# A change to a kernel

A Trainium2 kernel in raw Bass. Each change is traced through the code before it is run; then its result is given, and at the end why.

## The inputs

From the reference program:

~~~python
D_MODEL = 1024
BATCH = 1
SEQ = 512
DEPTH = 1
GRID_W = 64
CTX_LEN = 256
N_HEADS = 16
Q_RANK = 256
KV_RANK = 128
NOPE_DIM = 64
ROPE_DIM = 32
V_DIM = 64
ROPE_THETA = 10000.0
Q_BLOCK = 128
ATTN_SCALE = (NOPE_DIM + ROPE_DIM) ** -0.5
CONV_CH = D_MODEL
CONV_WIDTH = 31
CONV_HALF = CONV_WIDTH // 2
P_HEADS = 8
N_KEYS = 128
N_EXPERTS = N_KEYS * N_KEYS
P_DK = 256
P_TOPK = 16
P_CHUNK = 128
EPS = 1e-6
OFF_Q = 0
OFF_KV = Q_RANK
OFF_CONV = Q_RANK + KV_RANK + ROPE_DIM
OFF_GATE = OFF_CONV + 2 * CONV_CH
N_IN = OFF_GATE + 2 * D_MODEL
DEPTH_2 = 2
N_MIXERS = 2
N_A = (DEPTH_2 + 1) // 2
N_B = DEPTH_2 // 2
A_HEADS = 16
A_QK_DIM = 64
A_V_DIM = 64
A_KV_RANK = 256
IDX_HEADS = 8
IDX_DIM = 64
TOPK_MAX = 256
A_SPLITS = [A_HEADS * A_QK_DIM,
            A_HEADS * A_QK_DIM + A_KV_RANK,
            A_HEADS * A_QK_DIM + A_KV_RANK + IDX_HEADS * IDX_DIM,
            A_HEADS * A_QK_DIM + A_KV_RANK + IDX_HEADS * IDX_DIM + IDX_DIM]
A_IN = A_SPLITS[-1] + IDX_HEADS
def setup_inputs(seed=0):
    out = dict(first_inputs(seed))
    for name, value in second_inputs(seed + 1).items():
        if name != "x":
            out[name + "_2"] = value
    return out
def setup_inputs(seed=0):
    import zlib
    import numpy as np
    out = dict(_drawn_inputs(seed))
    spreads = {}
    factors = {'ctx': 3.555,
     'norm1_g': 5.769,
     'q_norm_g': 8.0,
     'kv_norm_g': 8.0,
     'conv_b': 6.969,
     'conv_ln_g': 5.741,
     'conv_ln_b': 8.0,
     'ada_b_2': 3.517,
     'a_kv_norm_2': 8.0,
     'b_subln_2': 8.0}
    for name, (base, spread) in spreads.items():
        noise = np.random.default_rng([zlib.crc32(name.encode()), seed]).standard_normal(out[name].shape)
        drawn = base * np.exp(spread * noise) if base else spread * noise
        out[name] = __import__('jax').numpy.asarray(drawn.astype(out[name].dtype))
    for name, factor in factors.items():
        out[name] = (out[name] * factor).astype(out[name].dtype)
    return out
~~~

## The kernel

This version passes the check below. Parts that the changes do not touch are left out, as marked.

~~~python
from contextlib import ExitStack
import numpy as np
import concourse.bass as bass
from concourse import mybir
F32 = mybir.dt.float32
F32R = mybir.dt.float32r
U32 = mybir.dt.uint32
ACT = mybir.ActivationFunctionType
ALU = mybir.AluOpType
AX = mybir.AxisListType
P = 128
D = 1024
# ... lines 13 to 28 left out
GB = ND // 32
GI = GB // 2
NORM_TILES = 78
IDX_H = 8
SEL = 128
FF = 4096
EPS1, EPS2 = 1e-6, 1e-5
NEG = -1e30
LOWEST = -3.0e38
TAKEN = -1.0e38
SCALE1 = float(QK) ** -0.5
SCALE2 = 64.0 ** -0.5
IW_SCALE = float(IDX_H) ** -0.5 * 64.0 ** -0.5
ALPHA = 4.0 ** 0.25
LAM_INIT = 0.8 - 0.6 * float(np.exp(-0.3))
BUCKETS = 32
GRID_W = 64
RING = 4
AHEAD = 3
BLOCKS = 8 * PAIRS
EARLY_CONV = 5 * (CONV_W + 1)
R_IN = 0
R_CONV = 1
R_GATE = R_CONV + 4
R_MLA = R_GATE + 4
R_WO = R_MLA + 2
R_PW = R_WO + 2
R_OUT = R_PW + 2
R_PQ = R_OUT + 2
R_UP = R_PQ + 10
R_G = R_UP + 6
R_F = R_G + GI + 1
R_DSA_IN = R_F + 45
R_DSA = R_DSA_IN + 2
R_AWO = R_DSA + 4
R_MLP1 = R_AWO + 2
R_DIFF = R_MLP1 + 16
R_BWO = R_DIFF + 6
R_MLP2 = R_BWO + 2
ROUNDS = R_MLP2 + 16
CHUNK_ROUNDS = NK // RING
EARLY = 13 + GI
LATE = CHUNK_ROUNDS - EARLY
CHUNKS = RING * CHUNK_ROUNDS
FUSED = RING * LATE
LAG = 2
STEPS = FUSED + CHUNKS
MOD_UP = 16
MODX_N = 32 + 96
MLA_MODS = 24
# ... lines 79 to 84 stand in the diff
for _name, _n in [("c", 8 * 4), ("b_mod", 48), ("ada_b", 96), ("norm1_g", 8), ("norm2_g", 8),
                  ("q_norm_g", 2), ("kv_norm_g", 1), ("conv_w", 8 * CONV_W), ("conv_b", 8),
                  ("conv_ln_g", 8), ("conv_ln_b", 8), ("final_g", 8), ("ln_g", 32), ("ln_b", 32),
                  ("a_kv_norm", 2), ("b_subln", 1)]:
    _cols[_name] = _at
    _at += _n
PACK = _at
BIAS_Z = 640
HALF = 4
ORDER = [("up", n) for n in range(LAG)]
for _n in range(CHUNKS):
    if _n + LAG < FUSED:
        ORDER.append(("up", _n + LAG))
    ORDER.append(("down", _n))
UP_AT = {n: i for i, (kind, n) in enumerate(ORDER) if kind == "up"}
DOWN_AT = {n: i for i, (kind, n) in enumerate(ORDER) if kind == "down"}
DOT_FUSED = 86
DOT_AT = {**{4 + k * (2 * FUSED - 4) // DOT_FUSED: k for k in range(DOT_FUSED)},
          **{2 * FUSED + k * (STEPS - 2 * FUSED - 4) // (NS - DOT_FUSED): DOT_FUSED + k
             for k in range(NS - DOT_FUSED)}}
DOT_STEP = {k: i for i, k in DOT_AT.items()}
UV_RING = 6
def weigh_step(n):
    return 2 if n < 2 else 2 * n if n < FUSED else max(2 * FUSED - 1, n + 2 * FUSED - FUSED - 2)
WEIGH_AT = {}
for _n in range(CHUNKS):
    WEIGH_AT.setdefault(weigh_step(_n), []).append(_n)
def low_step(n):
    if n == 0:
        return 2
    if n < FUSED - 1:
        return 2 * n + 1
    return weigh_step(n) if n <= FUSED else n + FUSED - 1
LOW_AT = {}
for _n in range(CHUNKS):
    LOW_AT.setdefault(low_step(_n), []).append(_n)
def build(nc, w_all, w_mods, w_modr, c_rows, x_t, ctx_t, pack, trig, trig_q, sub_keys, rel_bias, bias_hot, b_lambda, w_uv, out):
    gates_dram = nc.dram_tensor("gates_scratch", [16, P, T], F32).ap()
    peer_gate_dram = nc.dram_tensor("peer_gate_scratch", [P, CHUNK_ROUNDS, GB, P], F32).ap()
    act_dram = nc.dram_tensor("act_scratch", [EARLY, P, RING, ND], F32).ap()
    bias_row_dram = nc.dram_tensor("bias_row_scratch", [HEADS, P, BIAS_Z], F32)
    bias_rows = bias_row_dram.ap()
    crow_dram = nc.dram_tensor("crow_scratch", [1, D], F32)
    with ExitStack() as ctx:
        def sem(name):
            return ctx.enter_context(nc.semaphore(name))
        base = (nc.sbuf_base + 127) // 128 * 128
        def at(kb, name, shape, dt=F32):
            return nc.alloc_sbuf_tensor_at(name, shape, dt, offset=base + int(kb * 1024))
        raw = [at(4 * j, f"raw{j}", [P, 8, P]) for j in range(RING)]
# ... lines 135 to 137 left out
        mod_two = [at(125.5 + 50 + 8 * x, f"mod_two{x}", [P, 2, D]) for x in range(2)]
# ... lines 139 to 151 left out
        MODX = at(123.625, "MODX", [P, MODX_N])
        MOD2 = MODX[:, 32:MODX_N]
# ... lines 154 to 219 left out
        UV = [at(kb, f"UV{j}", [P, 2 * D]) for j, kb in enumerate((112, 48, S + 50, S + 58, S + 70, 104))]
        Z = [at(S + 4 * b, f"Z{b}", [P, D]) for b in range(NB)]
        crow2 = at(S + 78, "crow2", [P, D])
        crow3 = at(108, "crow3", [P, D])
        crow1 = at(S + 8, "crow1", [P, D])
# ... lines 225 to 272 left out
        hi_done, lo_done, unit_done = sem("hi_done"), sem("lo_done"), sem("unit_done")
        mod_landed = [sem(f"mod_landed{j}") for j in range(2)]
        up_in = [sem(f"up_in{q}") for q in range(4)]
        mod_rows, mod_copied, mod_ready = sem("mod_rows"), sem("mod_copied"), sem("mod_ready")
        modx_used = sem("modx_used")
# ... lines 278 to 280 left out
        met = {n: sem(f"met_{n}") for n in ("pe", "act", "dve")}
# ... lines 282 to 377 left out
        def act_squares(act, tl, src, n, w, ready=None):
# ... lines 379 to 392 left out
        def pe_sums(pe, tl, n, w, b=4):
            for k in range(n):
                pe_sum(pe, tl, k, n, w, b)
        def pe_sum(pe, tl, k, n, w, b=4, other=False):
# ... lines 397 to 416 left out
        def act_root(act, tl, n, w, e, b=4):
# ... lines 418 to 423 left out
        def dve_rinv(dve, tl, w, inv=rinv):
# ... lines 425 to 428 left out
        def dve_scale(dve, tl, src, k, w, inv=rinv):
# ... lines 430 to 439 left out
        def dve_scaled(dve, tl, src, n, w, hi=None, lo=None, inv=rinv):
# ... lines 441 to 446 left out
        def act_affine(act, tl, n, w, func, a, b, hi=None, dst=None, k0=0):
# ... lines 448 to 465 left out
        def pe_mean(pe, tl, src, k, b=5):
# ... lines 467 to 470 left out
        def dve_centre(dve, tl, src, b=5):
# ... lines 472 to 510 left out
        def pe_known(pe, tl, k, b):
            pe.wait_ge(x_made, tl["made"] + k + 1)
            ins = fold4(b, xk(k), k == 0, k == HALF - 1)
            if k == HALF - 1:
                ins.then_inc(sums_done, 1)
        def pe_about(pe, tl, b):
            pe.wait_ge(centred, tl["cen"] + 1)
            unfold4(b, t_sb[0][:, 0:P]).then_inc(sums_done, 1)
        def pe_square(pe, tl, k):
            if k == 0:
                pe.wait_ge(root_done, tl["root"])
                tl["root"] += 1
            pe.wait_ge(sq_done, tl["sq"] + 1)
            fold4(4, sq[tl["sq"] % 2], k == 0, k == KC - 1).then_inc(sums_done if k == KC - 1 else sq_used, 1)
            tl["sq"] += 1
        def pe_rest(pe, tl, k, b, final):
            if k < final:
                pe.wait_ge(centred, tl["cen"] + k + 2)
            else:
                pe.wait_ge(x_made, tl["made"] + k + 1)
            ins = fold4(b, xk(k), k == HALF, k == KC - 1)
            if k == KC - 1:
                ins.then_inc(sums_done, 1)
        def pe_spread(pe, tl, final, about, inverse):
            pe.wait_ge(centred, tl["cen"] + final + 2)
            unfold4(about, rinv[:, 0:P], sq_used).then_inc(sums_done, 1)
            pe.wait_ge(rinv_done, tl["root"])
            unfold4(inverse, rinv[:, 3 * P:4 * P]).then_inc(sums_done, 1)
            tl["cen"] += final + 3 + KC
            tl["made"] += KC
        def pe_dense8(pe, r0, pairs, tl, heads):
            made = tl["made"]
            pe_pair(pe, r0, 0, pairs, lambda k: pe.wait_ge(heads, k + 1))
            for n in range(2, 6):
                if n >= 4:
                    pe.wait_ge(x_made, made + n - 3)
                pe_unit(pe, r0 + n // 4, n % 4, n % 4, pairs).then_inc(unit_done, 1)
                pe_known(pe, tl, n - 2, 5)
            pe.wait_ge(x_made, made + 3)
            pe_split(pe, r0 + 1, 2, 2, pairs, lambda: pe_about(pe, tl, 6))
            for k in (0, 1):
                pe_square(pe, tl, k)
            def squares23():
                for k in (2, 3):
                    pe_square(pe, tl, k)
            pe.wait_ge(x_made, made + 4)
            pe_split(pe, r0 + 1, 3, 3, pairs, squares23)
            for k in range(HALF, KC):
                pe_rest(pe, tl, k, 5, 6)
                pe_square(pe, tl, k)
# ... lines 561 to 567 stand in the diff
        def _(sp):
            def weights(r, j):
                sp.wait_ge(lo_done, RING * r + j + 1 - RING)
                sp.dma_start(raw[j][:].rearrange("p a b -> p (a b)"),
                             w_all[r * RING + j]).then_inc(landed[j], 16)
            sp.dma_start(pk[:], pack).then_inc(consts_in, 16)
            sp.dma_start(X[:], x_t).then_inc(x_in, 16)
            for q in range(4):
                sp.dma_start(mod_up[q][:].rearrange("p a x -> p (a x)"), w_mods[q]).then_inc(up_in[q], 16)
            for j in range(RING):
                sp.dma_start(raw[j][:].rearrange("p a b -> p (a b)"), w_all[j]).then_inc(landed[j], 16)
                if j == 1:
                    sp.dma_start(CX[:], ctx_t).then_inc(ctx_in, 16)
            sp.dma_start(trig_sb[:], trig).then_inc(trig_in, 16)
            sp.dma_start(trig2[:], trig_q).then_inc(trig_in, 16)
# ... lines 583 to 588 stand in the diff
                weights(1, j)
            sp.wait_ge(norm_lo, 2 * KC)
            sp.dma_start(crow[:], bass.AP(c_rows.tensor, 0, [[0, P], [1, D]])).then_inc(crow_in, 16)
            with sp.Fori(2, R_MLA + 1) as r:
                for j in range(RING):
                    weights(r, j)
            for u in range(RING, 4 * RING):
                weights(R_MLA + u // RING, u % RING)
                for n in range(max(3 * (u - 6), 2), min(3 * (u - 5), MLA_MODS)):
                    modulation(n, n % 2)
                if u == 14:
                    for x in range(2):
                        modulation(MLA_MODS + x, x)
            for j in range(RING):
                for n in range(MLA_MODS + 2 + 2 * j, min(MLA_MODS + 4 + 2 * j, WO_MODS)):
                    modulation(n, n % 2)
                weights(R_PW, j)
            sp.wait_ge(unit_done, RING * R_WO)
            for x in range(2):
                modulation(WO_MODS + x, x)
            n = WO_MODS + 2
# ... lines 610 to 636 stand in the diff
            for j in range(3):
                weights(R_MLP1 + 1, j)
            sp.wait_ge(unit_done, RING * R_MLP1)
            for x in range(2):
                modulation(MLP_MODS + x, x)
            n = MLP_MODS + 2
            for u in range(64):
                weights(R_MLP1 + (u + 7) // RING, (u + 7) % RING)
                if mlp_mod(u) and n < MODX_N:
                    modulation(n, n % 2)
                    n += 1
            weights(R_DIFF + 1, 3)
            with sp.Fori(R_DIFF + 2, ROUNDS + 1) as r:
                for j in range(RING):
                    weights(r, j)
            for k in range(KC):
                sp.wait_ge(norm_f, NORM_TILES - KC + k + 1)
                sp.dma_start(out[:, k, :], X[:, k, :]).then_inc(out_done, 16)
            sp.wait_ge(out_done, 16 * KC)
        @block.gpsimd
        def _(pool):
            g = nc.gpsimd
            g.memset(cvec[:], 0.0).then_inc(cvec_zero, 1)
            g.memset(ones[:], 1.0)
            g.memset(ident[:], 0.0)
            g.memset(eps[:, 0:1], EPS1)
            g.memset(eps[:, 1:2], EPS2)
            g.memset(ypad[:], 0.0)
            g.iota(iota[:], pattern=[[1, P]], base=0, channel_multiplier=0,
                   allow_small_or_imprecise_dtypes=True)
            pool.drain()
            g.affine_select(out=ident[:], in_=ident[:], compare_op=ALU.not_equal, fill=1.0, base=0,
                            pattern=[[-1, P]], channel_multiplier=1).then_inc(consts_made, 1)
            with pool.Fori(0, GI) as i:
                for b in range(2):
                    pool.wait_ge(g_evac, 16 * i + 8 * b + 8)
                    pool.dma_start(peer_gate_dram[:, :, bass.ds(i * 2 + b, 1), :].rearrange("p r b x -> p r (b x)"),
                                   Gs[b][:].rearrange("p (r e) t -> p r (e t)", e=RING)).then_inc(g_out[b], 16)
            def gather(n):
                if n >= UV_RING:
                    pool.wait_ge(acc_done, n + 1 - UV_RING)
                g.indirect_dma_start(UV[n % UV_RING][:], None, w_uv,
                                     bass.IndirectOffsetOnAxis(ap=pair_i[:, n:n + 1], axis=0)).then_inc(
                                         uv_in[n % UV_RING], 16)
            def chunk_in(q):
                if q >= 2:
                    pool.wait_ge(w_done, RING * (q - 1))
                pool.dma_start(GL[q % 2][:], peer_gate_dram[:, (q + EARLY) % CHUNK_ROUNDS]).then_inc(gl_in[q % 2], 16)
                if q >= LATE:
                    pool.dma_start(act_in[q % 2][:], act_dram[q - LATE]).then_inc(act_back[q % 2], 16)
# ... lines 687 to 784 left out
        def act_selected(act):
            sc, A = nc.scalar, att[0]
            def exponential(u, m):
                w, x, c = (u % TB + 1) * P, 2 * u + m, (2 * u + m) % 4
                act.wait_ge(A["mx"], x + 1)
                sc.activation(E2[x % 6][:, 0:w], E2[x % 6][:, 0:w], ACT.Exp, bias=nmax[:, c:c + 1], scale=-1.0,
                              accum_out=psum_row[:, c:c + 1]).then_inc(A["ex"], 1)
# ... lines 792 to 814 left out
        def act_diff(act):
# ... lines 816 to 832 left out
            def exponentials(u):
                w, c = (u % TB + 1) * P, 2 * u % 4
                for m in range(2):
                    e = E2[(2 * u + m) % 6][:, 0:w]
                    act.wait_ge(A["mx"], 2 * u + m + 1)
                    sc.activation(e, e, ACT.Exp, bias=nmax[:, c + m:c + m + 1], scale=-1.0,
                                  accum_out=psum_row[:, c + m:c + m + 1]).then_inc(A["ex"], 1)
# ... lines 840 to 900 left out
        def act_mlp(act, tl, a, r0):
            sc, L = nc.scalar, mlp
            for i in range(2):
                for n in range(16):
# ... lines 905 to 909 left out
                    if (a, i, n) == (0, 0, 2):
                        act.dma_start(crow3[:], bass.AP(crow_dram, 0, [[0, P], [1, D]])).then_inc(crow_in, 16)
# ... lines 912 to 920 left out
        def _(act):
# ... lines 922 to 993 left out
            def piece_out(p, k, b):
# ... lines 995 to 999 left out
                elif k == 1:
                    sc.activation(KT[x][0][0:NOPE, T:KEYS], psf[0:NOPE, b * T:b * T + TC], ACT.Copy)
                    ins = sc.activation(KT[x][1][0:NOPE, T:KEYS], psf[NOPE:P, b * T:b * T + TC], ACT.Copy)
                elif k == 3:
                    sc.activation(QT[x][0][0:NOPE], psf[0:NOPE, b * T:b * T + T], ACT.Copy, scale=SCALE1)
                    ins = sc.activation(QT[x][1][0:NOPE], psf[NOPE:P, b * T:b * T + T], ACT.Copy, scale=SCALE1)
                elif k == 4:
                    ins = sc.activation(VT[:, 0:T], bank(b), ACT.Copy)
                elif k == 5:
                    ins = sc.activation(VT[:, T:KEYS], bank(b, TC), ACT.Copy)
                elif k == 6:
# ... lines 1011 to 1014 left out
            def exponential(t):
# ... lines 1016 to 1018 left out
                sc.activation(Pm[t % 3][:], bank(2 * (t % 2), KEYS), ACT.Exp, bias=nmax[:, t % 2:t % 2 + 1],
                              accum_out=psum_row[:, t % 2:t % 2 + 1]).then_inc(exp_done, 1)
# ... lines 1021 to 1074 left out
            act.dma_start(crow1[:], bass.AP(c_rows.tensor, D, [[0, P], [1, D]])).then_inc(crow_in, 16)
# ... lines 1076 to 1078 left out
            for n in range(8):
                hi_ahead(act, R_PW + n // 4, n % 4)
                if n == 1:
                    act.wait_ge(crow_in, 32)
                    sc.activation(crow1[:], crow1[:], ACT.Silu).then_inc(crow_done, 1)
                    act.wait_ge(crow_done, 2)
                    act.dma_start(crow_dram.ap(), crow1[0:1, :]).then_inc(crow_in, 16)
# ... lines 1086 to 1088 left out
            for n in range(8):
                hi_ahead(act, R_OUT + n // 4, n % 4)
# ... lines 1091 to 1093 left out
            act_affine(act, tl, KC, T, ACT.Identity, lambda k: gain[:, k, 0:1],
                       lambda k: MODX[:, 8 + k:9 + k], hi=rhk)
# ... lines 1096 to 1141 left out
            act.dma_start(crow2[:], bass.AP(crow_dram, 0, [[0, P], [1, D]])).then_inc(crow_in, 16)
# ... lines 1143 to 1194 left out
                    sc.activation(Z[b][:, h * T:h * T + T], bank(2 + h * NB + b), ACT.Copy).then_inc(rows_out, 1)
            for k in range(KC):
                act.wait_ge(x_made, k + 1)
                act_squares(act, tl, lambda x: X[:, k, :], 1, T)
            act_root(act, tl, KC, T, 0, 0)
            act_affine(act, tl, KC, T, ACT.Identity, lambda k: gain[:, k, 0:1],
                       lambda k: MOD2[:, k:k + 1], hi=rhk)
            act.dma_start(hotz[:], bias_hot).then_inc(tables_in, 16)
            act.dma_start(relb[0:BUCKETS, :], rel_bias).then_inc(tables_in, 16)
            for n in range(8):
                hi_ahead(act, R_DSA_IN + n // 4, n % 4)
                act.wait_ge(unit_done, RING * R_DSA_IN + n + 1)
                dst = kvT[:, n, :] if n < 2 else iqT[:, n - 2, :] if n < 6 else ikT[:] if n == 6 else None
                if dst is not None:
                    sc.activation(dst, bank(n), ACT.Copy).then_inc(ix_evac, 1)
                else:
                    sc.activation(iwT[0:IDX_H, :], psf[0:IDX_H, n * T:(n + 1) * T], ACT.Copy,
                                  scale=IW_SCALE).then_inc(ix_evac, 1)
            act.drain()
            act_squares(act, tl, lambda k: kvT[:, k, :], 2, T)
            act_root(act, tl, 2, T, 1)
            act.wait_ge(bias_mm, 1)
            sc.activation(brow[:], psf[0:HEADS, 6 * T:6 * T + BIAS_Z], ACT.Copy).then_inc(bias_mm, 1)
            act.wait_ge(bias_mm, 2)
            act.dma_start(bias_rows, brow[:].unsqueeze(1).to_broadcast([HEADS, P, BIAS_Z])).then_inc(bias_out, 16)
            for b in range(1, TB):
                if b == 2:
                    act_affine(act, tl, 2, T, ACT.Identity, lambda k: col("a_kv_norm", k), lambda k: 0.0,
                               hi=lambda k: KVH[:, k, :])
                for h in range(IDX_H):
                    n = (b - 1) * IDX_H + h
                    act.wait_ge(ix_mm, n + 1)
                    if n >= 2:
                        act.wait_ge(ix_add, n - 1)
                    w = (b + 1) * P
                    sc.activation(sq[n % 2][:, 0:w], bank(n % 4, w), ACT.Relu).then_inc(ix_relu, 1)
            act_sources(act)
            act.wait_ge(bias_out, 16)
            act_selected(act)
            act_residual_norm(act, tl, R_AWO, 0, 0)
            act_mlp(act, tl, 0, R_MLP1)
            act_post(act, tl, 0, 1, 7, 5)
            act.dma_start(lb_sb[:], bass.AP(b_lambda.tensor, 0, [[0, P], [1, 256]])).then_inc(tables_in, 16)
            act.wait_ge(lam_exp, 1)
            sc.activation(lam[:, 2:4], lam[:, 0:2], ACT.Exp).then_inc(lam_exp, 1)
            act_diff(act)
            act_residual_norm(act, tl, R_BWO, 1, 0)
            act_mlp(act, tl, 1, R_MLP2)
            act_post(act, tl, 1, 1, 7, 5)
        def dve_mod(dve, slot, times, at_col, row=crow):
# ... lines 1245 to 1250 stand in the diff
                m = g % 2
                def splits(b):
                    for k in range(k0 + b * (k1 - k0) // breaks, k0 + (b + 1) * (k1 - k0) // breaks):
                        lo_ahead(dve, r + k // RING, k % RING)
                dve.wait_ge(sc_evac, g + 1)
                v.memset(nmax[:, 0:1], 0.0)
                src = sc_sb[g]
                for b in range(TB):
                    v.max(top_v[m][:, b, 0:8], src[:, b, :])
                dve.drain()
                splits(0)
                for b in range(TB):
                    v.max_index(top_i[m][:, b, 0:8], top_v[m][:, b, 0:8], src[:, b, :])
                    v.match_replace(left[:, b, :], top_v[m][:, b, 0:8], src[:, b, :], LOWEST)
                dve.drain()
                splits(1)
                for b in range(TB):
                    v.max(top_v[m][:, b, 8:16], left[:, b, :])
                dve.drain()
                splits(2)
                for b in range(TB):
                    v.max_index(top_i[m][:, b, 8:16], top_v[m][:, b, 8:16], left[:, b, :])
                dve.drain()
                v.tensor_copy(top_f[m][:], top_i[m][:])
                if m == 0:
                    return
                h = g // 2
                splits(3)
                for lo, n, x0, x1, y in ((0, WIDE, 0, 4, TOPK), (WIDE, LONG, 4, TOPK, 4)):
                    v.tensor_tensor(cand[:, :, lo:lo + n].rearrange("p b (x y) -> p b x y", y=y),
                                    top_v[0][:, :, x0:x1].unsqueeze(3).to_broadcast([P, TB, x1 - x0, y]),
                                    top_v[1][:, :, 0:y].unsqueeze(2).to_broadcast([P, TB, x1 - x0, y]), ALU.add)
                dve.drain()
                splits(4)
                for b in range(TB):
                    v.max(best[:, b, 0:8], cand[:, b, :])
                dve.drain()
                splits(5)
                for b in range(TB):
                    v.max_index(best_i[:, b, 0:8], best[:, b, 0:8], cand[:, b, :])
                    v.match_replace(cand2[:, b, :], best[:, b, 0:8], cand[:, b, :], LOWEST)
                dve.drain()
                splits(6)
                for b in range(TB):
                    v.max(best[:, b, 8:16], cand2[:, b, :])
                dve.drain()
                splits(7)
                for b in range(TB):
                    v.max_index(best_i[:, b, 8:16], best[:, b, 8:16], cand2[:, b, :])
# ... lines 1300 to 1497 left out
                        dve_kept(dve, 8, 6, k)
            def inverse(p):
                dve.wait_ge(A["rt"], p + 1)
                v.reciprocal(rinv[:], root[:])
                dve.drain()
            def scaled(p):
                v.tensor_tensor(t_sb[0][:], bank(6), rinv[:], ALU.mult).then_inc(A["oh"], 1)
            def low(p):
                dve.wait_ge(A["ort"], p + 1)
                v.tensor_tensor(OL[:, p, :], f_sb[0][:], OH[:, p, :].bitcast(F32),
                                ALU.subtract).then_inc(A["ol"], 1)
            lo_ahead(dve, *unit_at(1, 0, 0))
            biased(0)
            lo_ahead(dve, *unit_at(1, 0, 1))
            lo_ahead(dve, *unit_at(1, 0, 2))
            for p in range(PAIRS):
                u, more = TB * p, p + 1 < PAIRS
                biased(u + 1)
                normalised(u)
                kept(p, 0)
                if more:
                    lo_ahead(dve, *unit_at(1, p + 1, 0))
                biased(u + 2)
                normalised(u + 1)
                kept(p, 1)
                if more:
                    lo_ahead(dve, *unit_at(1, p + 1, 1))
                biased(u + 3)
                normalised(u + 2)
                kept(p, 2)
                if p:
                    inverse(p - 1)
                normalised(u + 3)
                kept(p, 3)
                if more:
                    biased(u + 4)
                if p:
                    scaled(p - 1)
                if more:
                    lo_ahead(dve, *unit_at(1, p + 1, 2))
                if p:
                    low(p - 1)
            inverse(PAIRS - 1)
            scaled(PAIRS - 1)
            low(PAIRS - 1)
        def dve_mlp(dve, tl, a, r0):
            v, L = nc.vector, mlp
            g0 = 48 * a + 40
            def row_mod():
                n = tl["mod"]
# ... lines 1548 to 1554 stand in the diff
                    lo_ahead(dve, r0 + i * 8 + n // 4, n % 4)
                    if a == 0 and mlp_mod(32 * i + n):
                        row_mod()
                    dve.wait_ge(L["free"], 32 * a + 16 * i + n + 1)
                    if 16 * i + n >= 2:
                        dve.wait_ge(L["hh"], 32 * a + 16 * i + n - 1)
                    v.tensor_tensor(f_sb[n % 2][:], t_sb[n % 2][:], t_sb[n % 2][:],
                                    ALU.mult).then_inc(L["sq"], 1)
                    dve.wait_ge(L["hh"], 32 * a + 16 * i + n + 1)
                    v.tensor_tensor(HL[:, n, :], f_sb[n % 2][:], HH[:, n, :].bitcast(F32),
                                    ALU.subtract).then_inc(L["hl"], 1)
                    if i == 0 and 1 <= n <= KC:
                        dve_kept(dve, 16 * a, 7, n - 1)
                for n in range(16):
                    lo_ahead(dve, r0 + i * 8 + 4 + n // 4, n % 4)
                    if (i, n) == (1, 0):
                        if a == 0:
                            dve.drain()
                            v.tensor_tensor(MOD2[:, 40:48], MOD2[:, 40:48], col("ada_b", 40, 8), ALU.add)
                            dve.drain()
                        v.tensor_scalar(gain[:, :, 1], MOD2[:, g0:g0 + 8], 1.0, None, ALU.add)
                        dve.drain()
                    if a == 0:
                        row_mod()
                    if (i, n) == (1, 10):
                        dve_shift(dve, tl, 1, 5)
                    if n % 2:
                        d = n // 2
                        dve.wait_ge(unit_done, RING * (r0 + i * 8 + 4 + n // 4) + n % 4 + 1)
                        if i == 0:
                            v.tensor_copy(Y2[:, d, :], bank(4 + d % 4)).then_inc(L["acc"], 1)
                        else:
                            v.tensor_tensor(Y2[:, d, :], Y2[:, d, :], bank(4 + d % 4), ALU.add).then_inc(L["acc"], 1)
                            dve.drain()
                            v.scalar_tensor_tensor(X[:, d, :], Y2[:, d, :], gain[:, d, 1:2], X[:, d, :],
                                                   ALU.mult, ALU.add).then_inc(x_made, 1)
                            if d == HALF:
                                dve_known(dve, tl, 0)
            dve.drain()
            if a == 0:
                v.tensor_tensor(MOD2[:, 48:96], MOD2[:, 48:96], col("ada_b", 48, 48), ALU.add)
                dve.drain()
        @block.vector
        def _(dve):
            tl = Tally()
            v = nc.vector
            dve.wait_ge(consts_in, 16)
            dve.wait_ge(consts_made, 1)
            dve.wait_ge(x_in, 16)
            dve_total(dve, tl, f_sb[0], T)
# ... lines 1605 to 1646 left out
            def taps(c, lo, hi):
                for t in range(lo, min(hi, CONV_W)):
# ... lines 1649 to 1655 left out
                    elif t == 1:
# ... lines 1657 to 1726 left out
            def mod_sum(n):
                dve_mod(dve, n % 2, n // 2 + 1, MODX[:, n:n + 1])
# ... lines 1729 to 1734 left out
            for t in range(BLOCKS):
# ... lines 1736 to 1744 left out
                elif n == 1 and p:
                    low_part(p - 1)
                elif n == 2:
                    lo_ahead(dve, R_MLA + p // RING, p % RING)
                elif n == 3:
                    mod_sum(3 * p + 1)
                    mla_conv(p, 4, 5)
                elif n == 4:
# ... lines 1753 to 1755 left out
                elif n == 5:
                    mod_sum(3 * p + 2)
                elif n >= 6:
# ... lines 1759 to 1761 left out
            yk = lambda k: ypad[:, k, 0:T]
            vhk = lambda k: VH[:, k, :]
            vlk = lambda k: VL[:, k, :]
            dve_centre(dve, tl, yk)
            dve.wait_ge(gate_in, 16)
            for n in range(8):
                lo_ahead(dve, R_WO + n // 4, n % 4)
                dve.wait_ge(unit_done, RING * R_WO + n + 1)
                v.tensor_tensor(Mg[:, n, :], bank(n % 4), gate_sb[:, n, :], ALU.mult).then_inc(wo_evac, 1)
                if n == 2:
                    dve_rinv(dve, tl, T)
                    dve_scale(dve, tl, yk, 0, T)
                if n < 4:
                    for x in range(2):
                        mod_sum(MLA_MODS + 2 * n + x)
                if 3 <= n < 7:
                    for k in (2 * n - 5, 2 * n - 4):
                        if k < KC:
                            dve_scale(dve, tl, yk, k, T)
                        dve_low(dve, tl, vhk, vlk, k - 1, T)
            dve.drain()
            v.tensor_tensor(MODX[:, 0:WO_MODS], MODX[:, 0:WO_MODS], col("b_mod", MOD_UP, WO_MODS), ALU.add)
            dve.drain()
            def merged_low(n):
                dve.wait_ge(m_hi, n + 1)
                v.tensor_tensor(RL[:, n, :], Mg[:, n, :], RH[:, n, :].bitcast(F32),
                                ALU.subtract).then_inc(m_lo, 1)
            def out_mod(u):
                for x in range(out_mods(u)):
                    m = tl["mod"]
                    if m == WO_MODS:
                        dve.wait_ge(crow_done, 2)
                    dve_mod(dve, m % 2, m // 2 + 1, MODX[:, m:m + 1], crow1)
                    tl["mod"] += 1
            tl["mod"] = WO_MODS
            for n in range(8):
                if n == 0:
                    dve.wait_ge(gate_in, 32)
                if n == 4:
                    dve.wait_ge(gate_in2, 16)
                lo_ahead(dve, R_PW + n // 4, n % 4)
                out_mod(n)
                dve.wait_ge(unit_done, RING * R_PW + n + 1)
                v.tensor_tensor(f_sb[0][:], bank(n % 4), gate_sb[:, n, :], ALU.mult)
                dve.drain()
                v.tensor_tensor(Mg[:, n, :], Mg[:, n, :], f_sb[0][:], ALU.add).then_inc(pw_evac, 1)
                if n:
                    merged_low(n - 1)
            merged_low(7)
            v.scalar_tensor_tensor(gain[:, :, 0], MODX[:, 16:24], 1.0, col("norm2_g", 0, 8), ALU.add, ALU.mult)
# ... lines 1812 to 1817 stand in the diff
            dve_rinv(dve, tl, T)
            dve_scaled(dve, tl, xk, KC, T, rhk, rlk)
            dve_retrieve(dve, tl)
            meet(dve, "dve", tl)
            dve.wait_ge(e_tp, 4)
            for c in range(2, RING):
                lo_ahead(dve, R_UP + 5, c)
            iob = iota[:].unsqueeze(1).to_broadcast([P, 8, P])
            def hots(i, n):
                for s in range(n):
                    dve.wait_ge(g_mm, 16 * i + 2 * s + 2)
                    for x in range(8):
                        t = 8 * s + x
                        v.tensor_scalar(A1[s % 4][:, x, :], iota[:], ET[0][:, bass.ds(i * 64 + t, 1)],
                                        ET[2][:, bass.ds(i * 64 + t, 1)], ALU.is_equal, ALU.mult)
                    e2 = ET[1][:, bass.ds(i * 64 + 8 * s, 8)].unsqueeze(2).to_broadcast([P, 8, P])
                    v.tensor_tensor(B1[s % 4][:], e2, iob, ALU.is_equal).then_inc(hot_done, 1)
                    if s % 2:
                        lo_ahead(dve, i + R_G, s // 2)
            with dve.Fori(0, GI) as i:
                hots(i, 8)
            for c in range(RING):
                lo_ahead(dve, R_G + GI, c)
            def weigh(n):
                q, c = n // RING, n % RING
                if c == 0:
                    dve.wait_ge(gl_in[q % 2], 16 * (q // 2 + 1))
                    if q >= LATE:
                        dve.wait_ge(act_back[q % 2], 16 * ((q - LATE) // 2 + 1))
                if n < FUSED:
                    dve.wait_ge(up_free, RING * EARLY + RING + n + 1)
                if n >= 2:
                    dve.wait_ge(wl_done, n - 1)
                src = up_act[n % 2][:] if n < FUSED else act_in[q % 2][:, c, :]
                v.tensor_tensor(wf[n % 2][:].rearrange("p (b t) -> p b t", b=GB),
                                src.rearrange("p (b t) -> p b t", b=GB), GL[q % 2][:, :, 32 * c:32 * c + 32],
                                ALU.mult).then_inc(w_done, 1)
            def weigh_low(n):
                dve.wait_ge(wh_done, n + 1)
                v.tensor_tensor(WL[n % RING][:], wf[n % 2][:], WH[n % RING][:].bitcast(F32),
                                ALU.subtract).then_inc(wl_done, 1)
            def dot(n):
                u = UV[n % UV_RING]
                if n == 0:
                    dve.wait_ge(rows_out, 2)
                dve.wait_ge(uv_in[n % UV_RING], 16 * (n // UV_RING) + 16)
                v.scalar_tensor_tensor(u[:, 0:D], u[:, 0:D], 1.0, xrow[:], ALU.mult, ALU.mult,
                                       accum_out=pair_s[:, n:n + 1]).then_inc(dot_done, 1)
            def gathered(n):
                dve.wait_ge(pair_ready, 2 * n + 2)
                row, w = UV[n % UV_RING][:, D:2 * D], pair_w[:, n:n + 1]
                if n:
                    dve.wait_ge(acc_done, n)
                    ins = v.scalar_tensor_tensor(Y[:], row, w, Y[:], ALU.mult, ALU.add)
                else:
                    ins = v.tensor_scalar(Y[:], row, w, None, ALU.mult)
                ins.then_inc(acc_done, 1)
            for i in range(STEPS):
                if i in DOT_AT:
                    dot(DOT_AT[i])
                lo_ahead(dve, R_F + i // RING, i % RING)
                if i >= 2 * FUSED:
                    for n in LOW_AT.get(i, ()):
                        weigh_low(n)
                for n in WEIGH_AT.get(i, ()):
                    weigh(n)
                    if n in LOW_AT.get(i, ()):
                        weigh_low(n)
                if i < 2 * FUSED:
                    for n in LOW_AT.get(i, ()):
                        if n not in WEIGH_AT.get(i, ()):
                            weigh_low(n)
                if i in DOT_AT:
                    gathered(DOT_AT[i])
            for k in range(KC):
                dve.wait_ge(rows_tp, k + 2)
                v.scalar_tensor_tensor(X[:, k, :], bank(k), MODX[:, 24 + k:25 + k], X[:, k, :],
                                       ALU.mult, ALU.add).then_inc(x_made, 1)
            v.tensor_tensor(MOD2[:, 0:16], MOD2[:, 0:16], col("ada_b", 0, 16), ALU.add)
            dve.drain()
            v.scalar_tensor_tensor(gain[:, :, 0], MOD2[:, 8:16], 1.0, col("final_g", 0, 8), ALU.add, ALU.mult)
            dve.drain()
            dve_rinv(dve, tl, T)
            dve_scaled(dve, tl, xk, KC, T, rhk, rlk)
            v.tensor_scalar(gain[:, :, 1], col("final_g", 0, 8), ALPHA, None, ALU.mult)
            dve.drain()
            for k in range(KC):
                v.scalar_tensor_tensor(X[:, k, :], X[:, k, :], gain[:, k, 1:2], rinv[:],
                                       ALU.mult, ALU.mult)
            v.memset(relb[BUCKETS:BUCKETS + 1, :], NEG).then_inc(relb_made, 1)
            for n in range(8):
# ... lines 1909 to 1921 stand in the diff
            v.tensor_copy(IW[:].rearrange("p b h -> p (b h)"), bank(5, TB * IDX_H))
            dve_rinv(dve, tl, T)
            for k in range(2):
                dve_scale(dve, tl, lambda x: kvT[:, x, :], k, T)
            for b in range(1, TB):
                w = (b + 1) * P
                if b == 2:
                    for k in range(2):
                        dve_low(dve, tl, lambda x: KVH[:, x, :], lambda x: KVL[:, x, :], k, T)
                for h in range(IDX_H):
                    n = (b - 1) * IDX_H + h
                    dve.wait_ge(ix_relu, n + 1)
                    if h == 0:
                        v.tensor_scalar(score[b][:, 0:w], sq[n % 2][:, 0:w], IW[:, b, h:h + 1], None,
                                        ALU.mult).then_inc(ix_add, 1)
                    else:
                        v.scalar_tensor_tensor(score[b][:, 0:w], sq[n % 2][:, 0:w], IW[:, b, h:h + 1],
                                               score[b][:, 0:w], ALU.mult, ALU.add).then_inc(ix_add, 1)
                    dve.wait_ge(ix_add, n + 1)
                dve.drain().then_inc(ix_scored, 1)
            dve.wait_ge(ix_masked, TB - 1)
            with dve.Fori(0, SEL // 8 // RING) as i:
                for j in range(RING):
                    for b in range(1, TB):
                        v.max(top8[:, b, :], score[b][:, 0:(b + 1) * P])
                    dve.drain()
                    for b in range(1, TB):
                        v.match_replace(score[b][:, 0:(b + 1) * P], top8[:, b, :], score[b][:, 0:(b + 1) * P], TAKEN)
                    lo_ahead(dve, i + R_DSA, j)
                    dve.drain()
            for b in range(1, TB):
                v.tensor_scalar(M[b][:, 0:(b + 1) * P], score[b][:, 0:(b + 1) * P], TAKEN, NEG,
                                ALU.not_equal, ALU.mult)
            v.tensor_copy(ident_r[:], ident[:])
            dve.drain().then_inc(masks_made, 1)
            dve_selected(dve)
            dve_residual_norm(dve, tl, R_AWO, 0, 0)
            dve_mlp(dve, tl, 0, R_MLP1)
            dve_post(dve, tl, 0, 1, 0, 5)
            dve.wait_ge(tables_in, 64)
            for x in range(2):
                v.tensor_tensor(ss[0][:, 64 * x:64 * x + 64], lb_sb[:, 128 * x:128 * x + 64],
                                lb_sb[:, 128 * x + 64:128 * x + 128], ALU.mult)
            dve.drain()
            v.tensor_reduce(lam[:, 0:2], ss[0][:, 0:128].rearrange("p (a b) -> p a b", a=2), AX.X,
                            ALU.add).then_inc(lam_exp, 1)
            dve.wait_ge(lam_exp, 2)
            v.tensor_tensor(lam[:, 4:5], lam[:, 2:3], lam[:, 3:4], ALU.subtract)
            v.tensor_scalar(lam[:, 5:6], col("b_subln"), 1.0 - LAM_INIT, None, ALU.mult)
            dve.drain()
# ... lines 1972 to 1977 left out
        def pe_sources(pe):
            A, main, kv = att[0], slab(RH, RL), slab(KVH, KVL, 0, 2)
            def flip(p):
# ... lines 1981 to 1983 left out
                elif p >= 2:
# ... lines 1985 to 2151 left out
        def pe_mlp(pe, tl, a, r0):
            L, main = mlp, slab(RH, RL)
            for i in range(2):
                for n in range(16):
# ... lines 2156 to 2159 left out
                    elif i or n > 2:
                        pe_unit(pe, r0 + i * 8 + n // 4, n % 4, n % 4, main).then_inc(unit_done, 1)
                for n in range(16):
# ... lines 2163 to 2170 left out
                    elif (i, n) == (1, 15):
# ... lines 2172 to 2192 left out
        def _(pe):
# ... lines 2194 to 2248 left out
            def piece(p, k, b):
# ... lines 2250 to 2256 left out
                elif k in (1, 5):
                    ins = product(pp, (4 + k // 4,), bank(b, TC), [(CKH[:, T:KEYS], CKL[:, T:KEYS])])
                elif k == 2:
                    ins = product(pp, (2, 3), bank(b), cq)
                elif k == 3:
# ... lines 2262 to 2334 left out
            for n in range(8):
# ... lines 2336 to 2341 left out
                elif n > 1:
                    pe_unit(pe, R_PW + n // 4, n % 4, n % 4, slab(VH, VL)).then_inc(unit_done, 1)
            pe.wait_ge(lo_done, RING * R_OUT + 1)
# ... lines 2345 to 2349 left out
            for n in range(1, 8):
# ... lines 2351 to 2354 left out
                pe_unit(pe, R_OUT + n // 4, n % 4, n % 4, main).then_inc(unit_done, 1)
# ... lines 2356 to 2369 left out
            def queries(i, r):
                for j in range(RING):
# ... lines 2372 to 2378 left out
                    elif g > 1:
# ... lines 2380 to 2527 left out
def kernel(**inputs):
# ... lines 2529 to 2590 left out
    w_modr = rest.T.reshape(MODX_N, P, D)
# ... lines 2592 to 2600 left out
    arrays = {
        "w_all": w_all, "w_mods": w_mods, "w_modr": w_modr,
# ... lines 2603 to 2619 left out
~~~

## The check

Each version is built for the chip and then run in the instruction-level simulator with its race detector on. The run must end, and the outputs must be finite and agree with the reference within bounds. A version can fail by a data race, a semaphore race, a deadlock, NaN or inf, wrong values, a read of memory that it has not written, or a refusal by the build. The simulator fills memory that was never written with NaN and refuses most reads of bytes that still belong to an earlier tile. The race detector takes semaphore waits and drains, with what follows from them, as order. Queue order serves between TensorE's matmuls and transposes, except in the row-tile case below; on another engine it does not order a compute instruction's write after an earlier compute instruction's read, whatever the distance. It also counts as data races, when nothing orders them, two engines on one PSUM bank and 32-partition quadrant, reads included; two matmuls from different row tiles of one tiling mode into one bank and quadrant; and two Pool instructions in which different Q7 cores both read or both write the same 16 partitions, the cores being counted from each operand's start partition. A wait on an engine's compute instruction covers its earlier compute instructions. Most reads of SBUF or PSUM bytes last written under another tensor's name are refused, padding included.

## Change 1, to the kernel above

~~~diff
--- before.py
+++ after.py
@@ -79,6 +79,8 @@
 WO_MODS = MLA_MODS + 8
 OUT_MODS = WO_MODS + 24
 MLP_MODS = OUT_MODS + 16
+PW_MODS = WO_MODS + 12
+OUT_TWOS = (OUT_MODS - PW_MODS) // 2
 MOD_TWOS = (MLP_MODS - OUT_MODS) // 2
 _cols = {}
 _at = 0
@@ -561,7 +563,7 @@
             pe_spread(pe, tl, 6, 6, 7)
             pe_turning(3, 13)
         def out_mods(u):
-            return 0 if u in (0, 15) else 2 if u in (2, 4, 6) or u >= 8 else 1
+            return 1 if 1 <= u < 3 else 2 if 3 <= u < 8 else 0
         def mlp_mod(u):
             return u >= 8
         @block.sync
@@ -583,6 +585,11 @@
             def modulation(n, slot):
                 sp.wait_ge(modx_used, n - 1)
                 sp.dma_start(mod_in[slot][:], w_modr[n]).then_inc(mod_landed[slot], 16)
+            def modulation_two(n0, q):
+                n = n0 + 2 * q
+                sp.wait_ge(modx_used, n - 2 if q >= 2 else n0)
+                sp.dma_start(mod_two[q % 2][:], w_modr[n:n + 2].rearrange("c p d -> p c d")).then_inc(
+                    mod_landed[q % 2], 16)
             for x in range(2):
                 sp.dma_start(mod_in[x][:], w_modr[x]).then_inc(mod_landed[x], 16)
             for j in range(RING):
@@ -610,27 +617,27 @@
             for u in range(4, 20):
                 weights(R_PW + u // RING, u % RING)
                 for x in range(out_mods(u - 4)):
-                    if n < OUT_MODS:
+                    if n < PW_MODS:
                         modulation(n, n % 2)
                         n += 1
+                if u == 14:
+                    sp.wait_ge(unit_done, RING * R_OUT)
+                    for q in range(2):
+                        modulation_two(PW_MODS, q)
+                elif u >= 16:
+                    modulation_two(PW_MODS, u - 14)
             with sp.Fori(R_PW + 5, R_DSA_IN + 1) as r:
                 for j in range(RING):
                     weights(r, j)
             for u in range(RING, RING + 3):
                 weights(R_DSA_IN + u // RING, u % RING)
             sp.wait_ge(acc_done, NS)
-            def modulation_two(q):
-                n = OUT_MODS + 2 * q
-                if q >= 2:
-                    sp.wait_ge(modx_used, n - 2)
-                sp.dma_start(mod_two[q % 2][:], w_modr[n:n + 2].rearrange("c p d -> p c d")).then_inc(
-                    mod_landed[q % 2], 16)
             for q in range(2):
-                modulation_two(q)
+                modulation_two(OUT_MODS, q)
             for u in range(RING + 3, 4 * RING):
                 weights(R_DSA_IN + u // RING, u % RING)
                 if u - RING - 1 < MOD_TWOS:
-                    modulation_two(u - RING - 1)
+                    modulation_two(OUT_MODS, u - RING - 1)
             with sp.Fori(R_DSA_IN + 4, R_MLP1 + 1) as r:
                 for j in range(RING):
                     weights(r, j)
@@ -1245,6 +1252,13 @@
             dve.wait_ge(mod_landed[slot], 16 * times)
             nc.vector.scalar_tensor_tensor(mod_in[slot][:], mod_in[slot][:], 1.0, row[:], ALU.mult, ALU.mult,
                                            accum_out=at_col).then_inc(modx_used, 1)
+        def dve_mod_two(dve, tl, q, loads, row):
+            dve.wait_ge(mod_landed[q % 2], 16 * (loads + q // 2 + 1))
+            for x in range(2):
+                m, w = tl["mod"], mod_two[q % 2][:, x, :]
+                nc.vector.scalar_tensor_tensor(w, w, 1.0, row[:], ALU.mult, ALU.mult,
+                                               accum_out=MODX[:, m:m + 1]).then_inc(modx_used, 1)
+                tl["mod"] += 1
         def dve_retrieve(dve, tl):
             v = nc.vector
             def pick(g, r, k0, k1, breaks):
@@ -1548,7 +1562,7 @@
                 if n == MLP_MODS:
                     dve.wait_ge(crow_in, 80)
                 if n < MODX_N:
-                    dve_mod(dve, n % 2, (n - MOD_TWOS) // 2 + 1, MODX[:, n:n + 1], crow3)
+                    dve_mod(dve, n % 2, (n - MOD_TWOS - OUT_TWOS) // 2 + 1, MODX[:, n:n + 1], crow3)
                 tl["mod"] += 1
             for i in range(2):
                 for n in range(16):
@@ -1812,6 +1826,8 @@
             for n in range(8):
                 lo_ahead(dve, R_OUT + n // 4, n % 4)
                 out_mod(8 + n)
+                if 1 <= n <= OUT_TWOS:
+                    dve_mod_two(dve, tl, n - 1, PW_MODS // 2, crow1)
                 dve.wait_ge(unit_done, RING * R_OUT + n + 1)
                 v.scalar_tensor_tensor(X[:, n, :], bank(n % 4), MODX[:, n:n + 1], X[:, n, :],
                                        ALU.mult, ALU.add).then_inc(out_evac, 1)
@@ -1909,13 +1925,7 @@
                 lo_ahead(dve, R_DSA_IN + n // 4, n % 4)
                 if n == 0:
                     dve.wait_ge(crow_in, 64)
-                dve.wait_ge(mod_landed[n % 2], 16 * (OUT_MODS // 2 + n // 2 + 1))
-                for x in range(2):
-                    m = tl["mod"]
-                    row = mod_two[n % 2][:, x, :]
-                    v.scalar_tensor_tensor(row, row, 1.0, crow2[:], ALU.mult, ALU.mult,
-                                           accum_out=MODX[:, m:m + 1]).then_inc(modx_used, 1)
-                    tl["mod"] += 1
+                dve_mod_two(dve, tl, n, (PW_MODS + OUT_TWOS) // 2, crow2)
             dve.drain()
             v.tensor_tensor(MOD2[:, 16:40], MOD2[:, 16:40], col("ada_b", 16, 24), ALU.add)
             dve.wait_ge(iw_tp, 1)
~~~

### Trace

1. Hunks in order.
 - Constants: PW_MODS = 32+12 = 44 and OUT_TWOS = (56-44)//2 = 6. OUT_MODS 56, MLP_MODS 72 and MOD_TWOS 8 stay.
 - `out_mods`: now 1 for u = 1, 2; 2 for u = 3..7; 0 elsewhere.
 - SP `modulation_two(n0, q)`: moved up, waits `modx_used`, fills `mod_two[q % 2]`, increments `mod_landed`.
 - SP weight loop: singles stop at 44; pairs start at u = 14 behind a `unit_done` wait. The DSA loop calls the new function.
 - `dve_mod_two`: multiplies a pair in place with a row and writes two MODX columns.
 - MLP wait count: subtracts OUT_TWOS as well.
 - Vector OUT loop: calls `dve_mod_two` for n = 1..6 with crow1. The DSA loop uses the helper with crow2.

2. Do load and use counts agree? Vector in the PW loop uses 0,1,1,2,2,2,2,2 = 12 modulations, 32..43. SP loads 32 and 33 first, then n = 34: u=5 loads 34, u=6 loads 35, u=7 loads 36 and 37, u=8 loads 38 and 39, u=9 loads 40 and 41, u=10 loads 42 and 43, and at u=11 `if n < PW_MODS` stops it. In the OUT loop `out_mod(8 + n)` gives 0, and `dve_mod_two` runs q = 0..5, columns 44..55. SP issues q = 0, 1 at u=14 and q = 2..5 at u = 16..19. `tl["mod"]` ends at 56, as the DSA part expects.

3. Are the `mod_landed` thresholds right? Singles 0..43 give 22 loads per slot, and `loads = PW_MODS // 2` is 22. q=0 waits for load 23 of slot 0, q=1 for load 23 of slot 1, q=4 for load 25 of slot 0. Six pairs add 3 per slot: 25, which is `(PW_MODS + OUT_TWOS) // 2`. Eight DSA pairs add 4: 29. MLP n = 72 waits for (72-8-6)//2+1 = 30, n = 73 for 59//2+1 = 30 on the other slot, n = 127 for 113//2+1 = 57. Each matches its load number.

4. Can two loads in flight share one of those semaphores? The Trainium skill's DMA page warns that a later transfer's partial increments can fill an earlier count. For q=0 and q=1 `modx_used` must reach 44, so all singles have been waited for and consumed. q=2 waits for 46, after both reads of q=0; q=5 waits for 52, after both reads of q=3. Slot 0's next load therefore starts only after Vector's wait on the previous one. DSA q = 0, 1 wait for 56, which covers every OUT pair; `acc_done` stands before them too. The MLP singles wait for 71 and 72, beyond q=6's columns 68, 69 and q=7's earlier column respectively; for n = 73 on slot 1 the last slot-1 pair is 70, 71, finished at 72. For n = 72 on slot 0 the last pair is 68, 69, finished at 70. No overlap in either slot.

5. Does SP stall in a cycle with Vector? `weights(r, j)` waits for the low split four units back. Number units from R_PW: u=14 needs split 10, which is OUT unit 2; u=16 needs OUT unit 4, u=19 OUT unit 7. At OUT n=3 Vector runs `lo_ahead` first and then needs q=2, issued only after weights u=16, that is after the split of OUT unit 4. With no lookahead in `lo_ahead` this would hang. Its body is left out, so the lookahead L has to come from printed lines. In the passing DSA code, q=2 is issued after weights u=7, needing DSA unit 3 split, while Vector consumes q=2 at n=2 after that trip's `lo_ahead`. That code ends only if L is at least 1. The new pattern asks the same: q=0 needs OUT unit 2 at n=1, q=2 unit 4 at n=3, q=3 unit 5 at n=4, q=5 unit 7 at n=6. With L at least 1 every one is met.

6. Does a large L hang instead? In PW, SP stops after weights u=5 until mod 32 is used at n=1, whose `lo_ahead` needs unit 1+L, so L may be at most 4; the old code had this same stop (mod 34 waiting for 33). New trips: u=7 waits for counts 35 and 36, both met by Vector n=3, and n=3 needs weights at most 7. u=10 waits for 41 and 42, met at n=6, which needs at most 10. Last PW trip n=7 needs at most u=11, issued after that. In OUT with L=4, n=2 needs u=14, whose weights precede the new wait; n=3 needs u=15, behind q=0 and q=1, whose waits need only PW finished. n=6 needs u=18, behind q=3 with `modx_used` 48, met at n=2; n=7 needs u=19, behind q=4 with 50, met at n=3. No cycle for L from 1 to 4.

7. Does `sp.wait_ge(unit_done, RING * R_OUT)` at u=14 hold up the PW units it waits for? Their weights went out by u=7, and weights through OUT unit 6 are out before it. `modx_used` 44 is reached in Vector's PW trip n=7 from loads issued at u=10. Both arrive.

8. Row operand: crow1 is read through OUT n=6. The old code's `out_mod(14)` also read crow1 at n=6, so its life is no longer. The `crow_done` wait at m = 32 still occurs in `out_mod(1)`, before any pair. crow2's `crow_in` 64 wait remains before the DSA helper.

9. Bytes of `mod_two`: offsets 175.5 to 191.5 KiB, now written during OUT instead of after `acc_done`. What is live there in the PW and OUT phases stands in left-out allocation lines. The new waits cover all PE reads of PW (`unit_done`) and Vector through `out_mod(7)`. Vector's last `gate_sb`/`Mg` operations at PW n=7 come after that increment, so an alias with those would be exposed; no printed line places them there. The UV gathers, which overwrite these bytes later, follow the retrieval, which Vector traces after OUT n=6. The names read are the names written by the DMA.

10. Are the MODX readers safe? Each column 44..55 is written once; MOD2[:, 0:16] (32..47) is read after the drains in `dve_retrieve`, and MOD2[:, 16:40] after `dve.drain()`. OUT's own reads use MODX 0..7, and gain used 16..23. The in-place multiply has all SBUF operands and the same form as the passing code; the two halves do not overlap.

11. Weighing: the counts, thresholds and the SP/Vector interlock all close. The riskiest new access is the early DMA into `mod_two`; its printed guards are the `unit_done` wait and `modx_used` at 44. The remaining doubt is an alias in the unprinted layout, which would be a race. The forecast is a pass.

Verdict before the run: it passes the check (chance of passing: 77 in 100).

### Result

The version passed the check. It also gave the right result on a Trainium2 chip.

## Why change 1 passed

A near version failed with a semaphore race:

~~~text
SemaphoreRace: DVE (I-8662) waits for semaphore $110 mod_landed0 >= 352, which can be met by SP (I-479) (incremented it to 352) and also by SP (I-489) (incremented it to 368): on hardware the wait may pass after either.
~~~

From that version to this one:

~~~diff
--- before.py
+++ after.py
@@ -564,5 +564,5 @@
             pe_turning(3, 13)
         def out_mods(u):
-            return 1 if 1 <= u < 5 else 2 if 5 <= u < 9 else 0
+            return 1 if 1 <= u < 3 else 2 if 3 <= u < 8 else 0
         def mlp_mod(u):
             return u >= 8
@@ -588,6 +588,5 @@
             def modulation_two(n0, q):
                 n = n0 + 2 * q
-                if q >= 2:
-                    sp.wait_ge(modx_used, n - 2)
+                sp.wait_ge(modx_used, n - 2 if q >= 2 else n0)
                 sp.dma_start(mod_two[q % 2][:], w_modr[n:n + 2].rearrange("c p d -> p c d")).then_inc(
                     mod_landed[q % 2], 16)
~~~

The easiest place to break was the semaphore hand-over from single loads to pair loads: both increment `mod_landed[slot]`. The rule, given by the message and in step with the Trainium skill's advice of one semaphore per in-flight slot, is that a later load's increment must be ordered after an earlier load's wait, or after the increments which that wait counts.

In the near version `out_mods` put columns 42 and 43 at u = 8, the first OUT trip on Vector. Column 42 waits for 16 * (42 // 2 + 1) = 352. Pair q=0, the 23rd load on slot 0, raises it to 368. SP issued that pair after `sp.wait_ge(unit_done, RING * R_OUT)`, which orders it after the PW products, not after Vector's OUT trip 0 and not after the landing of column 42's load. The wait could therefore be met by column 42's load or by pair q=0's, exactly as the message says.

Here `sp.wait_ge(modx_used, n - 2 if q >= 2 else n0)` makes q=0 and q=1 wait for 44, a count reached only after columns 42 and 43 have passed their waits. The new `out_mods` also ends the singles in PW trip 7. Either edit alone was not run; the `modx_used` wait is the line that orders the two loads. In the kernel before the change, `acc_done` stood before the first pairs.

The trace in hindsight. Step 4 decided it: `modx_used` 44 before q=0 and q=1 means every single load has been waited for. Recounting steps 2, 3 and 4 gives the same values: 12 singles, 22, 25 and 29 loads per slot, then 30 for columns 72 and 73.

Step 10 is false where it says "Each column 44..55 is written once": the `ada_b` additions on `MOD2[:, 0:16]` and `MOD2[:, 16:40]` write 44..47 and 48..55 a second time, in order after the first.

Steps 5 and 6 inferred the range of `lo_ahead` from printed loops, its body being left out. Step 9 left a possible alias of `mod_two` open; the pass settles that, and the hang question, for the simulator, and the chip run gave the right result.

To carry over. When two streams of DMA loads share a completion semaphore, check that the first load of the second stream waits for a count proving that the last consumer wait of the first stream has passed, or that the loads which that wait counts have landed; a wait on another engine's progress does not by itself show either.
